# A change to a kernel

A Trainium2 kernel in raw Bass. Each change is traced through the code before it is run; then its result is given, and at the end why.

## The inputs

From the reference program:

~~~python
D_MODEL = 1024
BATCH = 1
SEQ = 256
DEPTH = 1
SSD_EXPAND = 2
SSD_INNER = SSD_EXPAND * D_MODEL
SSD_HEAD_DIM = 64
SSD_HEADS = SSD_INNER // SSD_HEAD_DIM
SSD_GROUPS = 4
SSD_STATE = 128
SSD_CONV = 4
SSD_CHUNK = 128
XBC_WIDTH = SSD_INNER + 2 * SSD_GROUPS * SSD_STATE
DIFF_HEADS = 8
DIFF_HEAD_DIM = D_MODEL // (2 * DIFF_HEADS)
DIFF_V_DIM = 2 * DIFF_HEAD_DIM
DIFF_WIDTH = DIFF_HEADS * DIFF_V_DIM
Q_BLOCK = 128
REL_BUCKETS = 32
REL_MAX_DIST = 128
MEM_LEN = 256
MEM_HEADS = 4
MEM_HEAD_DIM = D_MODEL // MEM_HEADS
N_EXPERTS = 64
TOP_K = 8
N_EXPERT_GROUPS = 8
TOP_GROUPS = 4
EXPERT_FF = 256
SHARED_FF = 256
ROUTED_SCALE = 2.5
DN_ALPHA = (2.0 * DEPTH) ** 0.25
DN_BETA = (8.0 * DEPTH) ** -0.25
NORM_EPS = 1e-5
IN_WIDTH = SSD_INNER + XBC_WIDTH + SSD_HEADS + 3 * DIFF_WIDTH + 2 * D_MODEL
kernel_name = "hybrid_ssd_diffattn_moe_deepnorm"
~~~

The reference program's inputs, by name, type and shape:

~~~text
x: float32 [1, 256, 1024]
mem: float32 [1, 256, 1024]
w_in: float32 [1, 1024, 10272]
conv_w: float32 [1, 4, 3072]
conv_b: float32 [1, 3072]
dt_bias: float32 [1, 32]
a_log: float32 [1, 32]
d_skip: float32 [1, 32]
ssd_norm_g: float32 [1, 2048]
lambda_q1: float32 [1, 64]
lambda_k1: float32 [1, 64]
lambda_q2: float32 [1, 64]
lambda_k2: float32 [1, 64]
subln_g: float32 [1, 128]
rel_bias: float32 [32, 8]
w_ssd_br: float32 [1, 2048, 1024]
w_diff_br: float32 [1, 1024, 1024]
w_mix_out: float32 [1, 1024, 1024]
ln1_g: float32 [1, 1024]
ln1_b: float32 [1, 1024]
w_cq: float32 [1, 1024, 1024]
w_ckv: float32 [1, 1024, 2048]
w_co: float32 [1, 1024, 1024]
ln2_g: float32 [1, 1024]
ln2_b: float32 [1, 1024]
w_router: float32 [1, 1024, 64]
router_bias: float32 [1, 64]
w_exp_gu: float32 [1, 64, 1024, 512]
w_exp_down: float32 [1, 64, 256, 1024]
w_sh_gu: float32 [1, 1024, 512]
w_sh_down: float32 [1, 256, 1024]
ln3_g: float32 [1, 1024]
ln3_b: float32 [1, 1024]
~~~

## The kernel

This version passes the check below. Parts that the changes do not touch are left out, as marked.

~~~python
import math
from contextlib import ExitStack
import numpy as np
import concourse.bass as bass
from concourse import mybir
F32 = mybir.dt.float32
F32R = mybir.dt.float32r
I32 = mybir.dt.int32
ALU = mybir.AluOpType
ACT = mybir.ActivationFunctionType
AX = mybir.AxisListType
P = 128
SEQ = 256
TB = SEQ // P
D = 1024
KB = D // P
INNER = 2048
SSD_HEADS = 32
HEAD = 64
GROUPS = 4
# ... lines 21 to 23 left out
NXB = XBC // P
XS_BLOCKS = INNER // P
DIFF_HEADS = 8
# ... lines 27 to 41 left out
EPS = 1e-5
LAM_INIT = 0.8 - 0.6 * math.exp(0.0)
SUBLN_SCALE = 1.0 - LAM_INIT
MASKED = -1.0e30
TILE = 4096
# ... lines 47 to 70 left out
C_ID, C_TRI, C_STRICT, C_ONES, C_IOTA = 0, 128, 256, 384, 512
# ... lines 72 to 75 left out
C_SSDG = C_CONVB + NXB
C_DSKIP = C_SSDG + XS_BLOCKS
C_SUBLN = C_DSKIP + XS_BLOCKS
# ... lines 79 to 85 left out
def out_index(kind, k=0):
    return OUT0[kind] + k
# ... lines 88 to 92 left out
def layer_kernel(nc, small, rows, lnp, xT_in, memT_in, x_in, wdense, wstream, wshd, out):
    ctx = ExitStack()
    with ctx:
        def sb(name, shape, offset, dt=F32):
            return nc.alloc_sbuf_tensor_at(name, shape, dt, offset=offset)
        def sem(name):
            return ctx.enter_context(nc.semaphore(name))
        KIB = 1024
# ... lines 101 to 115 left out
        exp_alog = tiny("exp_alog", [P, SSD_HEADS])
# ... lines 117 to 155 left out
        G = A + 8 * KIB
        FR = G + 8 * KIB
        E = FR + 8 * KIB
        C = E + 16 * KIB
        Z = C + 16 * KIB
        H = Z + 16 * KIB
        L = H + 16 * KIB
        SL3 = RING0 + 3 * 16 * KIB
        SL4 = SL3 + 16 * KIB
# ... lines 165 to 168 left out
        MEM = RING0 + 40 * KIB
# ... lines 170 to 176 left out
        rel = sb("rel", [P, DIFF_HEADS, SEQ], G)
        rel_flipped = sb("rel_flipped", [P, DIFF_HEADS, SEQ], H)
        ln1 = sb("ln1", [P, 2, D], Z + 8 * KIB)
        ln2 = sb("ln2", [P, 2, D], G)
        v = sb("v", [P, TB, D], FR)
        qT = sb("qT", [P, DIFF_HEADS, SEQ], E)
        kT = sb("kT", [P, DIFF_HEADS, SEQ], E + 8 * KIB)
        oT = qT
        oT_r = (sb("oT_hi", [P, DIFF_HEADS, SEQ], C, F32R), sb("oT_lo", [P, DIFF_HEADS, SEQ], E, F32R))
        xsdt = sb("xsdt", [P, TB, INNER], C)
        sqd = sb("sqd", [P, DIFF_HEADS, SEQ], C)
        xres = sb("xres", [P, TB, D], C + 8 * KIB)
        z = sb("z", [P, XS_BLOCKS, SEQ], Z)
        gt = sb("gt", [P, 2 * KB, SEQ], H)
        xc = sb("xc", [P, NXB, SEQ], SL4)
        yT_r = (sb("yT_hi", [P, XS_BLOCKS, SEQ], Z, F32R), sb("yT_lo", [P, XS_BLOCKS, SEQ], SL4, F32R))
        cbm = sb("cbm", [P, GROUPS, 3 * P], SL4 + XS_BLOCKS * KIB)
        memT = sb("memT", [P, KB, SEQ], MEM)
        memT_r = (sb("memT_hi", [P, KB, SEQ], G, F32R), sb("memT_lo", [P, KB, SEQ], MEM, F32R))
# ... lines 196 to 198 left out
        dec = sb("dec", [P, TB, 4, P], SL3)
        a_tri = [sb(f"a_tri_{n}", [P, TB, 4, P], SL3 + (4 + 7 * i) * KIB, F32R) for i, n in enumerate(("hi", "lo"))]
        bds = sb("bds", [P, 384], SL3)
        PADDED = SEQ + CONV - 1
        xpad = sb("xpad", [P, 4, PADDED], SL3 + 8 * KIB)
        acc = sb("acc", [P, 2, SEQ], SL3 + 8 * KIB + 4160)
# ... lines 205 to 211 stand in the diff
        qcT = sb("qcT", [P, KB, SEQ], Z + 8 * KIB)
        pc = sb("pc", [P, MEM_HEADS, TB, SEQ], H)
        pcT = sb("pcT", [P, MEM_HEADS, TB, SEQ], H + 8 * KIB)
        ocT_r = (sb("ocT_hi", [P, KB, SEQ], A, F32R), sb("ocT_lo", [P, KB, SEQ], Z, F32R))
# ... lines 216 to 253 left out
        W = [ctx.enter_context(nc.psum_tensor(f"work{i}", [P, 512], F32)) for i in range(4)]
        ident = cs[:, C_ID:C_ID + P]
# ... lines 256 to 258 left out
        ones = cs[:, C_ONES:C_ONES + P]
# ... lines 260 to 265 left out
        ssd_g = cs[:, C_SSDG:C_SSDG + XS_BLOCKS]
        d_skip = cs[:, C_DSKIP:C_DSKIP + XS_BLOCKS]
        subln = cs[:, C_SUBLN:C_SUBLN + 1]
# ... lines 269 to 271 left out
        rel_scratch = nc.dram_tensor("rel_scratch", [DIFF_HEADS, 384], F32, kind="Internal").ap()
# ... lines 273 to 293 left out
        seg_mm = sem("seg_mm")
        logit_mm = sem("logit_mm")
        y_mm = sem("y_mm")
        off_mm = sem("off_mm")
# ... lines 298 to 303 stand in the diff
        cav_mm = sem("cav_mm")
        score_mm = sem("score_mm")
        scoreT_mm = sem("scoreT_mm")
        hsT_mm = sem("hsT_mm")
# ... lines 308 to 328 left out
        attnT_cp = sem("attnT_cp")
        av_cp = sem("av_cp")
        z_silu = sem("z_silu")
        squared = sem("squared")
        gate_sig = sem("gate_sig")
        rms_sqrt = sem("rms_sqrt")
# ... lines 335 to 368 left out
        xs_cp = sem("xs_cp")
        amax_done = sem("amax_done")
        masked_dec = sem("masked_dec")
        attn_done = sem("attn_done")
# ... lines 373 to 379 stand in the diff
        ln_var = sem("ln_var")
        ln_done = sem("ln_done")
        cmax_done = sem("cmax_done")
        cprob_done = sem("cprob_done")
# ... lines 384 to 403 left out
        def two_blocks(bank):
            return bank[:].rearrange("p (b s) -> p b s", b=2)
# ... lines 406 to 410 left out
        def _(sp):
# ... lines 412 to 420 left out
            def expert_half(place, x, half):
                cols = slice(half * (TILE // 2), (half + 1) * (TILE // 2))
                sp.dma_start(places[place][half], wstream[x][:, cols]).then_inc(expert_ld[place][half], 16)
# ... lines 424 to 437 left out
            for m in range(RAW_TILES, CHUNK0["cvb"] // 2):
                dense_tile(m)
                if m == 7:
                    sp.wait_ge(rel_cp, 1)
                    sp.dma_start(rel_scratch, bds[0:DIFF_HEADS, :]).then_inc(rel_ld, 16)
                if m == 8:
                    sp.wait_ge(rel_ld, 16)
                    sp.dma_start(rel_flipped[:],
                                 bass.AP(rel_scratch.tensor, 0, [[1, P], [384, DIFF_HEADS], [1, SEQ]])
# ... lines 447 to 449 left out
            for m in range(CHUNK0["cvb"] // 2, CHUNK0["co"] // 2 + RAW_TILES):
# ... lines 451 to 457 left out
            sp.wait_ge(proj_ready, out_index("cvb", 3) + 1)
# ... lines 459 to 497 left out
        def _(pool):
            def decays(i):
                for t in range(TB):
# ... lines 501 to 504 left out
                    for dst, a in zip(a_tri, a_r):
                        nc.gpsimd.tensor_tensor(dst[:, t], tri.unsqueeze(1).to_broadcast([P, 4, P]),
                                                a[:, t, 4 * i:4 * i + 4].bitcast(F32).unsqueeze(2
                                                    ).to_broadcast([P, 4, P]), ALU.mult).then_inc(gdec_done, 1)
# ... lines 509 to 521 left out
            pool.wait_ge(y_mm, XS_BLOCKS // 2)
            pool.wait_ge(off_mm, XS_BLOCKS // 2)
            pool.wait_ge(xend_done, XS_BLOCKS // 2)
            pool.dma_start(xres[:], x_in).then_inc(xres_ld, 16)
            pool.wait_ge(proj_ready, out_index("ssd", KB - 1) + 1)
            pool.dma_start(ln1[:], lnp[0:1].rearrange("a b d -> (a b) d").partition_broadcast(P)).then_inc(ln_ld, 16)
            pool.wait_ge(proj_ready, out_index("cvb", 3) + 1)
# ... lines 529 to 534 left out
            nc.gpsimd.tensor_tensor(xres[:, 1, :], xres[:, 1, :], ln2[:, 1, :], ALU.add).then_inc(norm_pool, 1)
# ... lines 536 to 544 left out
        def _(act):
# ... lines 546 to 560 left out
            def leave_tokens(kind, k, dst, col0=0, then_round=True):
                c = col0 + k // TB * SEQ
                leave(kind, k, dst[:, k % TB, c:c + SEQ], then_round=then_round)
# ... lines 564 to 574 left out
            for b in range(NXB):
# ... lines 576 to 580 left out
                if b == 8:
# ... lines 582 to 584 left out
                    nc.scalar.activation(exp_alog[:], row[:, R_ALOG:R_ALOG + SSD_HEADS], ACT.Exp
# ... lines 586 to 588 left out
            for h in range(DIFF_HEADS):
# ... lines 590 to 603 left out
            for k in range(8):
                leave_tokens("v", k, v)
            for i in range(8):
# ... lines 607 to 618 left out
                for j in range(2):
                    leave(kind, k0 + j, dst[:, k0 + j, :])
                    if i == 7:
                        act.wait_ge(memT_ld, 16)
                        nc.scalar.activation(memT_r[0][:, 4 * j:4 * j + 4, :], memT[:, 4 * j:4 * j + 4, :], ACT.Copy
                                             ).then_inc(mem_rounded, 1)
                act.wait_ge(off_mm, i + 1)
                if i >= 1:
                    act.wait_ge(y_done, i)
# ... lines 628 to 632 left out
                nc.scalar.activation(attnT[:], W[0][:, 0:384], ACT.Copy).then_inc(attnT_cp, 1)
# ... lines 634 to 636 left out
                nc.scalar.activation(oT[:, i, :], W[1][:, 0:SEQ], ACT.Copy).then_inc(av_cp, 1)
                round_chunks(out_index(kind, k0 + 3))
            def squares_of_y(g):
                act.wait_ge(yz_done, g + 1)
                nc.scalar.activation(z[:, 4 * g:4 * g + 4, :], xc[:, 4 * g:4 * g + 4, :], ACT.Square
                                     ).then_inc(squared, 1)
            act.wait_ge(av_cp, DIFF_HEADS)
            for k in range(4):
                nc.scalar.activation(sqd[:, 2 * k:2 * k + 2, :], oT[:, 2 * k:2 * k + 2, :], ACT.Square
                                     ).then_inc(squared, 1)
            act.wait_ge(act_took, taken_count(out_index("z", 15)))
# ... lines 648 to 673 stand in the diff
                round_chunks(out_index("diff", (g + 2) % 4))
            for g in range(GROUPS):
                act.wait_ge(yT_done, 4 * g + 4)
                nc.scalar.activation(yT_r[0][:, 4 * g:4 * g + 4, :], xc[:, 4 * g:4 * g + 4, :], ACT.Copy
                                     ).then_inc(yT_rounded, 1)
                round_chunks(out_index("diff", 4 + g))
            for k in range(KB):
# ... lines 681 to 686 stand in the diff
                for t in range(TB):
                    act.wait_ge(ln_var, TB * which + t + 1)
                    nc.scalar.activation(rstd[:, t:t + 1], rvar[:, t:t + 1], ACT.Sqrt).then_inc(ln_sqrt, 1)
            def turned(dst, t):
                for k in (2 * t, 2 * t + 1):
                    act.wait_ge(xt_mm, k + 1)
                    nc.scalar.activation(dst[:, 4 * (k % 2):4 * (k % 2) + 4, k // 2 * P:(k // 2 + 1) * P],
# ... lines 694 to 701 stand in the diff
            leave_tokens("cvb", 3, vc, 512)
            for k in range(KB):
                leave("cq", k, qcT[:, k, :], scale=(D // MEM_HEADS) ** -0.5)
            for h in range(MEM_HEADS):
# ... lines 706 to 711 left out
                act.wait_ge(cpT_mm, h + 1)
                nc.scalar.activation(pcT[:, h], W[h][:].rearrange("p (k q) -> p k q", k=2), ACT.Copy
                                     ).then_inc(cpT_cp, 1)
            for h in range(MEM_HEADS):
# ... lines 716 to 721 stand in the diff
            for t in range(TB):
                act.wait_ge(xt_mm, 4 + 2 * t + 1)
                for k in range(4):
                    nc.scalar.activation(x2T[:, k, t * P:(t + 1) * P], W[2 * t][:, k * P:(k + 1) * P], ACT.Identity,
# ... lines 726 to 745 left out
            nc.scalar.activation(ident_r[:], ident, ACT.Copy).then_inc(hsT_cp, 1)
# ... lines 747 to 784 left out
            nc.scalar.activation(rstd[:, 0:1], rvar[:, 0:1], ACT.Sqrt).then_inc(ln_sqrt, 1)
# ... lines 786 to 791 left out
            step(nc.scalar.activation(half_square[:, 1:2], half_square[:, 1:2], ACT.Copy, scale=1.0 / D, bias=EPS))
            nc.scalar.activation(half_var[:, 0:1], half_square[:, 0:1], ACT.Sqrt, scale=1.0 / D,
                                 bias=half_square[:, 1:2]).then_inc(ln_sqrt, 1)
        @block.vector
        def _(ve):
            steps = [0]
            def link(ins):
                steps[0] += 1
                ins.then_inc(dve, 1)
                ve.wait_ge(dve, steps[0])
            tt = nc.vector.tensor_tensor
            ts = nc.vector.tensor_scalar
            stt = nc.vector.scalar_tensor_tensor
            split = [N_PLAIN]
            def chunk_rests(n):
                while split[0] < N_SPLIT and (split[0] < ROUNDED or DONE[split[0] - ROUNDED] <= n + 1):
                    q = split[0]
                    ve.wait_ge(w_rounded, q + 1 - N_PLAIN)
                    tt(w_lo[:, q % 6, :], raw[:, q % 6, :], w_hi[:, q % ROUNDED, :].bitcast(F32), ALU.subtract
                       ).then_inc(w_rest, 1)
                    split[0] += 1
# ... lines 813 to 819 left out
            def small_parameters():
                ve.wait_ge(small_in, 48)
                ve.wait_ge(rel_mm, 1)
                nc.vector.tensor_copy(bds[0:DIFF_HEADS, :], W[0][0:DIFF_HEADS, 0:384]).then_inc(rel_cp, 1)
                for k in range(2):
                    q = R_LAM + 128 * k
                    link(tt(lam_tmp[:], row[:, q:q + 64], row[:, q + 64:q + 128], ALU.mult))
                    nc.vector.tensor_reduce(lam_d[:, k:k + 1], lam_tmp[:], AX.X, ALU.add).then_inc(lam_dots, 1)
# ... lines 828 to 864 left out
            for c in (11, 9, 7, 5, 3, 1):
                link(tt(e, e, s2, ALU.mult))
                link(ts(e, e, 1.0 / c, None, ALU.add))
            chunk_rests(out_index("q", 2))
            link(tt(e, e, s, ALU.mult))
            link(ts(u, u, 0.0, None, ALU.max))
            link(stt(dt_v[:], e, 2.0, u, ALU.mult, ALU.add))
            tt(a_v[:], dt_v[:], exp_alog[:].unsqueeze(1).to_broadcast([P, TB, SSD_HEADS]), ALU.mult
# ... lines 873 to 877 left out
            chunk_rests(out_index("k", 6))
            ve.wait_ge(cb_mm, GROUPS)
            for g in range(GROUPS):
                bank = W[(1 + g) % 4]
                tt(cbm[:, g].rearrange("p (a l) -> p a l", a=3)[:, 0:3:2, :],
                   bank[:, 0:384].rearrange("p (a l) -> p a l", a=3)[:, 0:3:2, :],
                   tri.unsqueeze(1).to_broadcast([P, 2, P]), ALU.mult).then_inc(cb_cp, 1)
                nc.vector.tensor_copy(cbm[:, g, P:2 * P], bank[:, P:2 * P]).then_inc(cb_cp, 1)
            for k in range(8):
                t, quad = k // 4, k % 4
                if quad == 0:
                    chunk_rests(out_index("k", 7) if t == 0 else out_index("v", 0))
                ve.wait_ge(xs_mm, k + 1)
                tt(xsdt[:, t, quad * 512:(quad + 1) * 512].rearrange("p (h e) -> p h e", h=8),
                   W[(1 + k) % 4][:].rearrange("p (h e) -> p h e", h=8),
                   dt_v[:, t, quad * 8:(quad + 1) * 8].unsqueeze(2).to_broadcast([P, 8, HEAD]), ALU.mult
                   ).then_inc(xs_cp, 1)
            chunk_rests(out_index("v", 5))
            ve.wait_ge(flip_cp, 4)
            for i in range(8):
# ... lines 898 to 900 left out
                for m in range(2):
                    o = m * 384
                    for c, (o2, w, r0) in enumerate(((0, P, P), (P, SEQ, 0))):
                        ins = nc.vector.tensor_tensor_reduce(
                            lg[:, o + o2:o + o2 + w], W[m][:, o2:o2 + w], rel[:, i, r0:r0 + w], 1.0, -3.0e38,
                            ALU.add, ALU.max, a_max[:, 2 * m + c:2 * m + c + 1])
                        link(ins)
                ts(a_neg[:], a_max[:], -1.0, None, ALU.mult).then_inc(amax_done, 1)
                for t in range(TB):
                    ve.wait_ge(seg_exp, 2 * i + t + 1)
                    tt(dec[:, t], dec[:, t],
                       cbm[:, i // 2, 2 * t * P:(2 * t + 1) * P].unsqueeze(1).to_broadcast([P, 4, P]), ALU.mult
                       ).then_inc(masked_dec, 1)
                n = out_index("z", 4 * i)
                chunk_rests(n - 1)
                ve.wait_ge(prob_exp, 4 * i + 4)
                link(nc.vector.reciprocal(a_rcp[:], a_sum[:]))
                link(ts(a_rcp[:, 2:4], a_rcp[:, 2:4], neg_lam[:, 0:1], None, ALU.mult))
                ts(lg[:, 384:512], lg[:, 384:512], a_rcp[:, 2:3], None, ALU.mult)
                link(ts(lg[:, 512:768], lg[:, 512:768], a_rcp[:, 3:4], None, ALU.mult))
                stt(attn[:, 0:P], lg[:, 0:P], a_rcp[:, 0:1], lg[:, 384:512], ALU.mult, ALU.add)
                stt(attn[:, P:384], lg[:, P:384], a_rcp[:, 1:2], lg[:, 512:768], ALU.mult, ALU.add
                    ).then_inc(attn_done, 1)
                if i == 7:
                    for g in range(2):
                        ve.wait_ge(mem_rounded, g + 1)
                        tt(memT_r[1][:, 4 * g:4 * g + 4, :], memT[:, 4 * g:4 * g + 4, :],
                           memT_r[0][:, 4 * g:4 * g + 4, :].bitcast(F32), ALU.subtract).then_inc(mem_rest, 1)
                chunk_rests(n)
                ve.wait_ge(y_mm, i + 1)
                for j in range(2):
                    b = 2 * i + j
                    link(stt(xc[:, b, :], xc[:, b, :], d_skip[:, b:b + 1], W[2][:, j * SEQ:(j + 1) * SEQ],
                             ALU.mult, ALU.add))
                ve.wait_ge(fac_exp, i + 1)
                link(tt(yo[:], W[3][:, 0:SEQ].rearrange("p (b l) -> p b l", b=2), fac[:], ALU.mult))
                tt(xc[:, 2 * i:2 * i + 2, P:SEQ], xc[:, 2 * i:2 * i + 2, P:SEQ], yo[:], ALU.add).then_inc(y_done, 1)
                chunk_rests(n + 1)
            chunk_rests(out_index("gate", 15))
            for g in range(GROUPS):
                ve.wait_ge(z_silu, g + 1)
                ve.wait_ge(y_done, 2 * g + 2)
# ... lines 943 to 983 stand in the diff
                ve.wait_ge(proj_ready, n + 1)
                ve.wait_ge(gate_sig, k // 4 + 1)
                tt(mixT[:, k, :], S[n % 4][:, 0:SEQ], gt[:, KB + k, :], ALU.mult).then_inc(dve_took, 1)
                if k < GROUPS - 1:
                    scale_y(k + 1)
                if k >= GROUPS:
                    g = k - GROUPS
                    ve.wait_ge(yT_rounded, g + 1)
                    tt(yT_r[1][:, 4 * g:4 * g + 4, :], xc[:, 4 * g:4 * g + 4, :],
                       yT_r[0][:, 4 * g:4 * g + 4, :].bitcast(F32), ALU.subtract).then_inc(yT_rest, 1)
                chunk_rests(n)
            for k in range(KB):
# ... lines 996 to 1000 left out
                tt(mixT[:, k, :], mixT[:, k, :], gt[:, k, :], ALU.add).then_inc(mix_done, 1)
# ... lines 1002 to 1004 left out
                chunk_rests(n)
            def variance(t, pieces):
                link(nc.vector.bn_aggr(mv[:, t, :], bn[:, t, 0:pieces].rearrange("p c s -> p (c s)")))
                ts(neg_mean[:, t:t + 1], mv[:, t, 0:1], -1.0, None, ALU.mult)
                link(ts(rvar[:, t:t + 1], mv[:, t, 1:2], EPS, None, ALU.add))
                nc.vector.reciprocal(rvar[:, t:t + 1], rvar[:, t:t + 1]).then_inc(ln_var, 1)
            def add_output(kind, before_last=None):
                for k in range(8):
# ... lines 1013 to 1018 left out
                    stt(part, part, ALPHA, S[n % 4][:, 0:SEQ], ALU.mult, ALU.add).then_inc(dve_took, 1)
                    ve.wait_ge(dve_took, taken_count(n))
                    ins = nc.vector.bn_stats(bn[:, t, c, :], part)
                    if c == 3:
                        link(ins)
                        variance(t, 4)
                    chunk_rests(n)
# ... lines 1026 to 1045 stand in the diff
                part = (slice(None), slice(4 * (k % 2), 4 * (k % 2) + 4), slice(k // 2 * P, (k // 2 + 1) * P))
                tt(x1T_r[1][part], W[k][:].rearrange("p (b t) -> p b t", b=4), x1T_r[0][part].bitcast(F32),
                   ALU.subtract).then_inc(xt_rest, 1)
                if k == 1:
                    chunk_rests(out_index("cvb", 1))
            chunk_rests(out_index("cvb", 3))
            chunk_rests(out_index("cq", 7))
            def cross_probabilities(h):
                ve.wait_ge(cprob_exp, TB * h + TB)
                link(nc.vector.reciprocal(c_rcp[:, h, :], c_sum[:, h, :]))
                for t in range(TB):
                    ts(pc[:, h, t, :], pc[:, h, t, :], c_rcp[:, h, t:t + 1], None, ALU.mult).then_inc(cprob_done, 1)
# ... lines 1058 to 1071 left out
            for t in range(TB):
                ve.wait_ge(xt_mm, 4 + 2 * t + 2)
                for k in range(4, KB):
                    ts(x2T[:, k, t * P:(t + 1) * P], W[2 * t + 1][:, (k - 4) * P:(k - 3) * P], ln2_g[:, k:k + 1],
                       ln2_b[:, k:k + 1], ALU.mult, ALU.add).then_inc(x2T_dve, 1)
# ... lines 1077 to 1085 left out
            link(tt(choice[:], turned_scores, row[:, R_RB:R_RB + EXPERTS].unsqueeze(1).to_broadcast([P, TB, EXPERTS]),
                    ALU.add))
# ... lines 1088 to 1092 left out
            link(tt(gsc[:], max8[:, :, :, 0], max8[:, :, :, 1], ALU.add))
            other = gsc[:].unsqueeze(2).to_broadcast([P, TB, EGROUPS, EGROUPS])
            own = gsc[:].unsqueeze(3).to_broadcast([P, TB, EGROUPS, EGROUPS])
# ... lines 1096 to 1099 left out
            link(tt(gcmp[:], gcmp[:], geq[:], ALU.add))
            link(nc.vector.tensor_reduce(goff[:], gcmp[:], AX.X, ALU.add))
            link(ts(gmask[:], goff[:], TOP_GROUPS - 0.5, None, ALU.is_lt))
            link(ts(goff[:], gmask[:], -MASKED, MASKED, ALU.mult, ALU.add))
            for t in range(TB):
                by_group = masked[:, t].rearrange("p (g e) -> p g e", g=EGROUPS)
                link(tt(by_group, choice[:, t].rearrange("p (g e) -> p g e", g=EGROUPS),
                        gmask[:, t].unsqueeze(2).to_broadcast([P, EGROUPS, 8]), ALU.mult))
                link(tt(by_group, by_group, goff[:, t].unsqueeze(2).to_broadcast([P, EGROUPS, 8]), ALU.add))
# ... lines 1109 to 1111 left out
            ts(sel[:], choice[:], -MASKED, None, ALU.is_gt).then_inc(sel_done, 1)
            ve.wait_ge(sel_done, 1)
            link(tt(gates_e[:], scores[:], sel[:], ALU.mult))
            link(nc.vector.tensor_reduce(w_sum[:], gates_e[:], AX.X, ALU.add))
            link(nc.vector.reciprocal(w_rcp[:], w_sum[:]))
            for t in range(TB):
                link(ts(gates_e[:, t, :], gates_e[:, t, :], w_rcp[:, t:t + 1], ROUTED_SCALE, ALU.mult, ALU.mult))
# ... lines 1119 to 1129 left out
            tt(zero_r[:], ones, ones, ALU.subtract).then_inc(onehot_done, 1)
# ... lines 1131 to 1150 left out
            cur, width = 0, 1
            while width < EXTRA:
# ... lines 1153 to 1155 left out
                cur, width = 1 - cur, 2 * width
# ... lines 1157 to 1219 left out
            for t in range(TB):
                if t:
                    ve.wait_ge(ln_sqrt, 2 * TB + 2)
                for c in range(2):
                    cols = slice(c * 512, (c + 1) * 512)
# ... lines 1225 to 1234 left out
        def _(pe):
            mm = nc.tensor.matmul
# ... lines 1237 to 1268 left out
            def token_major(kind, k, act_r, midway=None, ready=None):
                n = out_index(kind, k)
                q, t = CHUNK0[kind] + k // TB * 2, k % TB
                bank_free(n)
                if t == 0:
                    chunk_here(q)
                    chunk_here(q + 1)
                for kb in range(KB):
                    if kb == 4 and midway is not None:
                        midway()
                    if ready is not None:
                        pe.wait_ge(ready[0], kb // ready[1] + 1)
                    rows, cols = slice(t * P, (t + 1) * P), kb % 4
                    if q < N_SPLIT:
                        w_h, w_l = chunk(q + kb // 4, SEQ)
                        parts = ((act_r[0], w_h), (act_r[1], w_h), (act_r[0], w_l))
                    else:
                        parts = ((act_r, raw[:, (q + kb // 4) % 6, :].rearrange("p (k c) -> p k c", c=SEQ)),)
                    for j, (a, w) in enumerate(parts):
                        last = mm(S[n % 4][:, 0:SEQ], a[:, kb, rows], w[:, cols, :], start=(kb + j == 0),
                                  stop=(kb == KB - 1 and j == len(parts) - 1))
                last.then_inc(proj_ready, 1)
# ... lines 1291 to 1320 left out
            for k in range(4):
                mm(W[k][:], flip, rel_flipped[:, 2 * k:2 * k + 2, :], start=True, stop=True).then_inc(flip_mm, 1)
            feature_major("k", 6, xT_r)
            pe.wait_ge(flip_cp, 4)
            mm(W[0][:, 0:SSD_HEADS], strict, a_v[:, 0, :], start=True, stop=True).then_inc(end_mm, 1)
            pe.wait_ge(conv_silu, NXB)
            for g in range(GROUPS):
                if g == 3:
                    pe.wait_ge(small_exp, 4)
                bank = W[(1 + g) % 4]
                bT, cT = xc[:, XS_BLOCKS + g, :], xc[:, XS_BLOCKS + GROUPS + g, :]
                mm(bank[:, 0:SEQ], bT[:, 0:P], cT, start=True, stop=True)
                mm(bank[:, SEQ:384], bT[:, P:SEQ], cT[:, P:SEQ], start=True, stop=True).then_inc(cb_mm, 1)
            feature_major("k", 7, xT_r)
            for k in range(8):
                t, quad = k // 4, k % 4
                if k == 4:
                    token_major("v", 0, xT_r)
# ... lines 1339 to 1342 left out
                for j in range(4):
                    last = nc.tensor.transpose(W[(1 + k) % 4][:, j * P:(j + 1) * P],
                                               xc[:, 4 * quad + j, t * P:(t + 1) * P], ident)
                last.then_inc(xs_mm, 1)
            for k in range(1, 8):
                token_major("v", k, xT_r)
            for i in range(8):
                for t in range(TB):
# ... lines 1351 to 1353 left out
                    else:
                        pe.wait_ge(y_done, i)
                    for j in range(2):
                        last = mm(W[2 + t][:], strict_r[:], a_tri[j][:, t].rearrange("p h l -> p (h l)"),
                                  start=(j == 0), stop=(j == 1))
                    last.then_inc(seg_mm, 1)
                if i >= 1:
                    pe.wait_ge(attnT_cp, i)
                    pe.wait_ge(av_cp, i)
                if i == 0:
                    pe.wait_ge(act_took, taken_count(out_index("k", 7)))
                for q0, q1 in ((0, P), (P, SEQ)):
                    for m in range(2):
                        r = slice(HEAD * m, HEAD * m + HEAD)
                        last = mm(W[m][:, q0:q0 + q1], qT[r, i, q0:q1], kT[r, i, 0:q1], start=True, stop=True)
# ... lines 1369 to 1374 left out
                for j in range(2):
                    for t in range(TB):
                        for h in range(2):
                            c = 256 * i + P * j + HEAD * h
                            last = mm(W[2][HEAD * h:HEAD * h + HEAD, j * SEQ + t * P:j * SEQ + (t + 1) * P],
# ... lines 1380 to 1382 left out
                for j in range(2):
                    mm(W[3][:, j * P:(j + 1) * P], xend[:, 2 * j:2 * j + 2, :].rearrange("p h e -> p (h e)"),
                       cbm[:, i // 2, P:2 * P], start=True, stop=True)
                for j in range(2):
                    for h in range(2):
                        a_h = a_v[:, 1, 4 * i + 2 * j + h:4 * i + 2 * j + h + 1].to_broadcast([P, HEAD])
                        last = mm(W[3][HEAD * h:HEAD * h + HEAD, SEQ + j * P:SEQ + (j + 1) * P], a_h, tri,
# ... lines 1390 to 1392 left out
                for j in range(3):
                    last = nc.tensor.transpose(W[0][:, j * P:(j + 1) * P], attn[:, j * P:(j + 1) * P], ident)
# ... lines 1395 to 1398 left out
                    pe.wait_ge(act_took, taken_count(out_index("v", 7)))
                pe.wait_ge(attnT_cp, i + 1)
                mm(W[1][:, 0:SEQ], v[:, 0, i * P:(i + 1) * P], attnT[:, 0:SEQ], start=True, stop=False,
# ... lines 1402 to 1431 stand in the diff
                feature_major("ssd", k, yT_r, chunks=2, ready=(yT_rest, 0) if k == 0 else None)
            for k in range(8):
                token_major("mix", k, mixT_r, ready=(mixT_rest, 1) if k == 0 else None)
            def turn(t):
                for c in range(2):
                    for j in range(4):
                        last = nc.tensor.transpose(W[2 * t + c][:, j * P:(j + 1) * P],
# ... lines 1439 to 1448 stand in the diff
            token_major("cvb", 3, memT_r)
            for k in range(KB):
                feature_major("cq", k, x1T_r, ready=(xt_rest, 2) if k == 0 else None)
            for h in range(MEM_HEADS):
                pe.wait_ge(act_took, taken_count(out_index("cq", 2 * h + 1)))
                for t in range(TB):
                    for c in range(2):
                        last = mm(W[h][:, t * SEQ:(t + 1) * SEQ], qcT[:, 2 * h + c, t * P:(t + 1) * P],
                                  kcT[:, 2 * h + c, :], start=(c == 0), stop=(c == 1))
                last.then_inc(clog_mm, 1)
            for h in range(MEM_HEADS):
                pe.wait_ge(cprob_done, TB * (h + 1))
                for kb in range(2):
                    for t in range(TB):
                        last = nc.tensor.transpose(W[h][:, kb * SEQ + t * P:kb * SEQ + (t + 1) * P],
                                                   pc[:, h, t, kb * P:(kb + 1) * P], ident)
                last.then_inc(cpT_mm, 1)
            for h in range(MEM_HEADS):
                pe.wait_ge(cpT_cp, h + 1)
                for c in range(2):
                    for kb in range(2):
                        last = mm(W[h][:, c * SEQ:(c + 1) * SEQ], vc[:, kb, (2 * h + c) * P:(2 * h + c + 1) * P],
                                  pcT[:, h, kb, :], start=(kb == 0), stop=(kb == 1))
                last.then_inc(cav_mm, 1)
            for k in range(8):
                token_major("co", k, ocT_r, ready=(cav_rest, 2) if k == 0 else None)
# ... lines 1475 to 1481 left out
            for kb in range(KB):
                last = mm(W[0][0:EXPERTS, 0:SEQ], w_router[:, kb, :], x2T[:, kb, :], start=(kb == 0),
                          stop=(kb == KB - 1))
            last.then_inc(score_mm, 1)
            def turn_scores():
                pe.wait_ge(score_sig, 1)
                for t in range(TB):
                    last = nc.tensor.transpose(W[0][:, SEQ + t * EXPERTS:SEQ + (t + 1) * EXPERTS],
                                               scoresT[0:EXPERTS, t * P:(t + 1) * P], ident[0:EXPERTS, 0:EXPERTS])
                last.then_inc(scoreT_mm, 1)
            token_major("sh", 0, x2T, midway=turn_scores)
            token_major("sh", 1, x2T)
            token_major("sh", 2, x2T)
            pe.wait_ge(sel_done, 1)
            mm(W[2][:, 0:EXPERTS], tri, sel[:, 0, :], start=True, stop=True)
            mm(W[2][:, EXPERTS:2 * EXPERTS], ones, sel[:, 0, :], start=True, stop=False)
            mm(W[2][:, EXPERTS:2 * EXPERTS], tri, sel[:, 1, :], start=False, stop=True)
            mm(W[2][:, 2 * EXPERTS:3 * EXPERTS], ones, sel[:, 0, :], start=True, stop=False)
            mm(W[2][:, 2 * EXPERTS:3 * EXPERTS], ones, sel[:, 1, :], start=False, stop=True).then_inc(rank_mm, 1)
            token_major("sh", 3, x2T)
            def turn_shared(t):
                pe.wait_ge(sh_done, t + 1)
                for c in range(2):
                    last = nc.tensor.transpose(W[1][:, t * SEQ + c * P:t * SEQ + (c + 1) * P],
                                               hh[:, c * P:(c + 1) * P], ident)
                last.then_inc(hsT_mm, 1)
            def gather(block, bank, buf, done):
                parts = [(x, t) for t in range(TB) for x in (x2h, x2l)]
                for b in range(2):
                    for k, (x, t) in enumerate(parts):
                        last = mm(bank[:, b * SEQ:(b + 1) * SEQ], x[:, t, (block + b) * P:(block + b + 1) * P],
# ... lines 1513 to 1585 left out
            def expert_pairs(i):
                for jj in range(ROUND):
                    buf, col = jj // 2 % 2, (jj % 2) * P
# ... lines 1589 to 1679 left out
    def tiles(w, cols, kbs=KB):
# ... lines 1681 to 1731 left out
~~~

## The check

Each version is built for the chip and then run in the instruction-level simulator with its race detector on. The run must end, and the outputs must be finite and agree with the reference within bounds. A version can fail by a data race, a semaphore race, a deadlock, NaN or inf, wrong values, a read of memory that it has not written, or a refusal by the build. The simulator fills memory that was never written with NaN and refuses most reads of bytes that still belong to an earlier tile.

## Change 1, to the kernel above

~~~diff
--- before.py
+++ after.py
@@ -205,7 +205,8 @@
         fac = sb("fac", [P, 2, P], SL3 + 8 * KIB)
         yo = sb("yo", [P, 2, P], SL3 + 9 * KIB)
         xend = sb("xend", [P, 4, HEAD], SL3 + 10 * KIB)
-        rms = sb("rms", [P, 8, 512], SL3)
+        rms = sb("rms", [P, 2 * DIFF_HEADS + 2 * GROUPS], SL3)
+        rms_cols = (slice(0, 2 * DIFF_HEADS), slice(2 * DIFF_HEADS, 2 * DIFF_HEADS + 2 * GROUPS))
         kcT = sb("kcT", [P, KB, SEQ], E + 8 * KIB)
         vc = sb("vc", [P, TB, D], FR)
         x1T_r = (sb("x1T_hi", [P, KB, SEQ], A, F32R), sb("x1T_lo", [P, KB, SEQ], Z, F32R))
@@ -298,6 +299,7 @@
         attnT_mm = sem("attnT_mm")
         av_mm = sem("av_mm")
         ssq_mm = sem("ssq_mm")
+        rms_mm = sem("rms_mm")
         xt_mm = sem("xt_mm")
         clog_mm = sem("clog_mm")
         cpT_mm = sem("cpT_mm")
@@ -373,7 +375,6 @@
         y_done = sem("y_done")
         yz_done = sem("yz_done")
         rms_rcp = sem("rms_rcp")
-        ssq_took = sem("ssq_took")
         yT_done = sem("yT_done")
         oT_done = sem("oT_done")
         mix_done = sem("mix_done")
@@ -648,26 +649,25 @@
             for g in range(GROUPS):
                 nc.scalar.activation(z[:, 4 * g:4 * g + 4, :], z[:, 4 * g:4 * g + 4, :], ACT.Silu).then_inc(z_silu, 1)
                 leave("ck", g, kcT[:, g, :])
+            def root(branch):
+                cols = rms_cols[branch]
+                act.wait_ge(rms_rcp, branch + 1)
+                nc.scalar.activation(rms[:, cols], rms[:, cols], ACT.Sqrt).then_inc(rms_sqrt, 1)
             for k in range(GROUPS):
                 squares_of_y(k)
                 leave("ck", GROUPS + k, kcT[:, GROUPS + k, :])
-            def root(k):
-                w = 512 if k < GROUPS else SEQ
-                act.wait_ge(rms_rcp, k + 1)
-                nc.scalar.activation(rms[:, k, 0:w], rms[:, k, 0:w], ACT.Sqrt).then_inc(rms_sqrt, 1)
-            for k in range(GROUPS):
-                root(k)
+                if k == 0:
+                    root(0)
             for g in range(2):
                 act.wait_ge(oT_done, 4 * g + 4)
                 nc.scalar.activation(oT_r[0][:, 4 * g:4 * g + 4, :], oT[:, 4 * g:4 * g + 4, :], ACT.Copy
                                      ).then_inc(oT_rounded, 1)
             leave_tokens("cv", 0, vc)
             leave_tokens("cv", 1, vc)
+            root(1)
             leave_tokens("cv", 2, vc)
             leave_tokens("cv", 3, vc)
             act.wait_ge(act_took, taken_count(out_index("gate", 15)))
-            for k in range(GROUPS):
-                root(GROUPS + k)
             for g in (2, 3, 0, 1):
                 nc.scalar.activation(gt[:, 4 * g:4 * g + 4, :], gt[:, 4 * g:4 * g + 4, :], ACT.Sigmoid
                                      ).then_inc(gate_sig, 1)
@@ -681,6 +681,7 @@
                 act.wait_ge(mix_done, k + 1)
                 nc.scalar.activation(mixT_r[0][:, k, :], mixT[:, k, :], ACT.Copy).then_inc(mixT_rounded, 1)
                 round_chunks(out_index("ssd", k))
+            nc.scalar.activation(exp_alog[:, 0:1], ones[:, 0:1], ACT.Sqrt)
             for k in range(8):
                 round_chunks(out_index("mix", k))
             def norm_sqrt(which):
@@ -694,8 +695,8 @@
                                          W[k][:].rearrange("p (b t) -> p b t", b=4), ACT.Copy).then_inc(xt_cp, 1)
             norm_sqrt(0)
             leave_tokens("cvb", 0, vc, 512)
+            leave_tokens("cvb", 1, vc, 512)
             turned(x1T_r[0], 0)
-            leave_tokens("cvb", 1, vc, 512)
             leave_tokens("cvb", 2, vc, 512, then_round=False)
             turned(x1T_r[0], 1)
             round_chunks(out_index("cvb", 2))
@@ -716,6 +717,7 @@
                 act.wait_ge(cav_mm, h + 1)
                 nc.scalar.activation(ocT_r[0][:, 2 * h:2 * h + 2, :], W[h][:].rearrange("p (k q) -> p k q", k=2), ACT.Copy
                                      ).then_inc(cav_cp, 1)
+            nc.scalar.activation(exp_alog[:, 0:1], ones[:, 0:1], ACT.Sqrt)
             for k in range(8):
                 round_chunks(out_index("co", k))
             norm_sqrt(1)
@@ -943,41 +945,34 @@
                 tt(xc[:, 4 * g:4 * g + 4, :], xc[:, 4 * g:4 * g + 4, :], z[:, 4 * g:4 * g + 4, :], ALU.mult
                    ).then_inc(yz_done, 1)
                 chunk_rests(out_index("ck", g))
-            def mean_squares(k):
-                w, width, factor = (512, P, SUBLN_SCALE ** 2) if k < GROUPS else (SEQ, INNER // GROUPS, 1.0)
-                ve.wait_ge(ssq_mm, k + 1)
-                ts(rms[:, k, 0:w], W[k % 4][:, 0:w], 1.0 / width / factor, EPS / factor, ALU.mult, ALU.add
-                   ).then_inc(ssq_took, 1)
-            def invert(k):
-                w = 512 if k < GROUPS else SEQ
-                ve.wait_ge(ssq_took, k + 1)
-                nc.vector.reciprocal(rms[:, k, 0:w], rms[:, k, 0:w]).then_inc(rms_rcp, 1)
+            def inverse_rms(branch):
+                width, factor = ((P, SUBLN_SCALE ** 2), (INNER // GROUPS, 1.0))[branch]
+                cols = rms_cols[branch]
+                ve.wait_ge(ssq_mm, branch + 1)
+                link(ts(rms[:, cols], W[branch][:, cols], 1.0 / width / factor, EPS / factor, ALU.mult, ALU.add))
+                nc.vector.reciprocal(rms[:, cols], rms[:, cols]).then_inc(rms_rcp, 1)
+            inverse_rms(0)
+            chunk_rests(out_index("ck", 5))
             for k in range(GROUPS):
-                mean_squares(k)
-            for k in range(GROUPS):
-                invert(k)
-                chunk_rests(out_index("ck", 4 + k))
-            for k in range(GROUPS):
-                ve.wait_ge(rms_sqrt, k + 1)
+                ve.wait_ge(rms_mm, k + 1)
                 for j in range(2):
                     h = 2 * k + j
-                    stt(oT[:, h, :], oT[:, h, :], subln, rms[:, k, j * SEQ:(j + 1) * SEQ], ALU.mult, ALU.mult
+                    stt(oT[:, h, :], oT[:, h, :], subln, W[(k + 1) % 4][:, j * SEQ:(j + 1) * SEQ], ALU.mult, ALU.mult
                         ).then_inc(oT_done, 1)
+            chunk_rests(out_index("ck", 7))
             for g in range(2):
                 ve.wait_ge(oT_rounded, g + 1)
                 tt(oT_r[1][:, 4 * g:4 * g + 4, :], oT[:, 4 * g:4 * g + 4, :],
                    oT_r[0][:, 4 * g:4 * g + 4, :].bitcast(F32), ALU.subtract).then_inc(oT_rest, 1)
+            inverse_rms(1)
             chunk_rests(out_index("cv", 1))
-            for k in range(GROUPS):
-                mean_squares(GROUPS + k)
-                invert(GROUPS + k)
             chunk_rests(out_index("cv", 3))
             ve.wait_ge(yz_done, GROUPS)
             def scale_y(g):
-                ve.wait_ge(rms_sqrt, GROUPS + g + 1)
+                ve.wait_ge(rms_mm, GROUPS + g + 1)
                 for b in range(4 * g, 4 * g + 4):
-                    stt(xc[:, b, :], xc[:, b, :], ssd_g[:, b:b + 1], rms[:, GROUPS + g, 0:SEQ], ALU.mult, ALU.mult
-                        ).then_inc(yT_done, 1)
+                    stt(xc[:, b, :], xc[:, b, :], ssd_g[:, b:b + 1], W[2 + g // 2][:, g % 2 * SEQ:(g % 2 + 1) * SEQ],
+                        ALU.mult, ALU.mult).then_inc(yT_done, 1)
             scale_y(0)
             for k in range(KB):
                 n = out_index("diff", k)
@@ -1026,20 +1021,23 @@
             def normalise(which, t):
                 ve.wait_ge(ln_sqrt, TB * which + t + 1)
                 return ts(xres[:, t, :], xres[:, t, :], mv[:, t, 0:1], rstd[:, t:t + 1], ALU.subtract, ALU.mult)
-            def normalise_in_two(t, weights):
+            def subtract_mean(t, weights):
                 link(stt(xres[:, t, :], xres[:, t, :], neg_mean[:, t:t + 1], weights[:, 0, :], ALU.add, ALU.mult))
+            def scale_and_bias(t, weights):
                 ve.wait_ge(ln_sqrt, t + 1)
                 stt(xres[:, t, :], xres[:, t, :], rstd[:, t:t + 1], weights[:, 1, :], ALU.mult, ALU.add
                     ).then_inc(ln_done, 1)
             def first_norm_begun():
                 ve.wait_ge(ln_ld, 16)
-                normalise_in_two(0, ln1)
+                subtract_mean(0, ln1)
             def gain_bias(t, weights):
                 link(tt(xres[:, t, :], xres[:, t, :], weights[:, 0, :], ALU.mult))
                 tt(xres[:, t, :], xres[:, t, :], weights[:, 1, :], ALU.add).then_inc(ln_done, 1)
             ve.wait_ge(xres_ld, 16)
             add_output("mix", before_last=first_norm_begun)
-            normalise_in_two(1, ln1)
+            scale_and_bias(0, ln1)
+            subtract_mean(1, ln1)
+            scale_and_bias(1, ln1)
             chunk_rests(out_index("cvb", 0))
             for k in range(4):
                 ve.wait_ge(xt_cp, k + 1)
@@ -1402,30 +1400,50 @@
                    skip_group_check=True)
                 mm(W[1][:, P:SEQ], v[:, 1, i * P:(i + 1) * P], attnT[:, SEQ:384], start=False, stop=True,
                    skip_group_check=True).then_inc(av_mm, 1)
-            def sums_of_squares(k):
-                pe.wait_ge(squared, k + 1)
-                if k < GROUPS:
-                    if k == 0:
-                        pe.wait_ge(attnT_cp, 8)
-                        pe.wait_ge(av_cp, 8)
-                        pe.wait_ge(y_done, 8)
-                    last = mm(W[k][:], ones, sqd[:, 2 * k:2 * k + 2, :], start=True, stop=True)
+            def sums_of_squares(branch):
+                if branch == 0:
+                    pe.wait_ge(squared, GROUPS)
+                    pe.wait_ge(attnT_cp, 8)
+                    for h in range(DIFF_HEADS):
+                        for t in range(TB):
+                            last = mm(W[0][:, TB * h + t:TB * h + t + 1], sqd[:, h, t * P:(t + 1) * P], ones[:, 0:1],
+                                      start=True, stop=True)
                 else:
-                    g = k - GROUPS
-                    pe.wait_ge(ssq_took, g + 1)
-                    for j in range(4):
-                        last = mm(W[g][:, 0:SEQ], ones, z[:, 4 * g + j, :], start=(j == 0), stop=(j == 3))
+                    pe.wait_ge(squared, 2 * GROUPS)
+                    pe.wait_ge(oT_done, 2)
+                    for g in range(GROUPS):
+                        for t in range(TB):
+                            c = 2 * DIFF_HEADS + TB * g + t
+                            for j in range(4):
+                                last = mm(W[1][:, c:c + 1], z[:, 4 * g + j, t * P:(t + 1) * P], ones[:, 0:1],
+                                          start=(j == 0), stop=(j == 3))
                 last.then_inc(ssq_mm, 1)
+            def spread(bank, col, c):
+                for t in range(TB):
+                    last = mm(bank[:, col + t * P:col + (t + 1) * P], rms[:, c + t:c + t + 1].to_broadcast([P, P]), ident,
+                              start=True, stop=True)
+                return last
             pe.wait_ge(mem_rest, 2)
             for k in range(8):
                 feature_major("ck", k, memT_r)
                 if k == 3:
-                    for g in range(GROUPS):
-                        sums_of_squares(g)
-            for g in range(GROUPS):
-                sums_of_squares(GROUPS + g)
+                    sums_of_squares(0)
+                if k == 5:
+                    pe.wait_ge(rms_sqrt, 1)
+                    pe.wait_ge(av_cp, 8)
+                    pe.wait_ge(y_done, 8)
+                    for h in range(DIFF_HEADS):
+                        last = spread(W[(h // 2 + 1) % 4], h % 2 * SEQ, TB * h)
+                        if h % 2:
+                            last.then_inc(rms_mm, 1)
+            sums_of_squares(1)
             for k in range(4):
                 token_major("cv", k, memT_r)
+                if k == 2:
+                    pe.wait_ge(rms_sqrt, 2)
+                    pe.wait_ge(oT_done, 6)
+                    for g in range(GROUPS):
+                        spread(W[2 + g // 2], g % 2 * SEQ, 2 * DIFF_HEADS + TB * g).then_inc(rms_mm, 1)
             for k in range(KB):
                 feature_major("diff", k, oT_r, ready=(oT_rest, 0) if k == 0 else None)
             for k in range(KB):
@@ -1439,10 +1457,10 @@
                                                    xres[:, t, (4 * c + j) * P:(4 * c + j + 1) * P], ident)
                     last.then_inc(xt_mm, 1)
             token_major("cvb", 0, memT_r)
-            pe.wait_ge(rms_rcp, 2 * GROUPS)
+            token_major("cvb", 1, memT_r)
+            pe.wait_ge(yT_done, XS_BLOCKS)
             pe.wait_ge(ln_done, 1)
             turn(0)
-            token_major("cvb", 1, memT_r)
             token_major("cvb", 2, memT_r)
             pe.wait_ge(ln_done, 2)
             turn(1)
~~~

### Trace

1. Diff, in order.
   - `rms` shrinks to [P, 24] at SL3, with `rms_cols` 0:16 and 16:24.
   - Semaphore `rms_mm` is added and `ssq_took` removed.
   - ACT: `root(0)` follows the leave of ck4, and `root(1)` follows cv1. Two dummy Sqrt instructions write `exp_alog[:, 0:1]`. The leave of cvb1 moves before `turned(.., 0)`.
   - DVE: `inverse_rms` replaces `mean_squares`/`invert`. The oT and xc scalings read W banks. `normalise_in_two` is split.
   - PE: squares are summed into columns of W[0] and W[1], and `spread` broadcasts rms into W banks. cvb1 goes before `turn(0)`, whose wait becomes yT_done 16.

2. Arithmetic of the sums. `mm(W[0][:, 2h+t], sqd[:, h, tP:], ones[:, 0:1])` computes lhsT.T @ rhs, which gives the token sum on partition = token. h=0,t=0 fills column 0 and h=7,t=1 fills column 15, matching cols 0:16. Branch 1 uses c = 16+2g+t, so 16..23 in W[1], and DVE reads `W[1][:, 16:24]`. Each four-step group finishes before the next `start=True` clears the bank's bits, so no open partial sum is lost. Factors and EPS match the removed code.

3. `spread`: the stationary operand is a step-0 broadcast of an fp32 [P,1] column and the moving operand is `ident`, so out[m,n] = rms[n]. The feature rows all receive the token's value. The printed `a_h ... to_broadcast([P, HEAD])` is the same operand form in a matmul. The h pairs go to W[1], W[2], W[3], W[0], and DVE reads `W[(k + 1) % 4]` for k=0..3, which agrees. The `stt` instructions have one PSUM tensor input each, which is legal for VectorE.

4. Is `rms` memory free when first written? SL3 held `dec`. PE's last use of `dec` is bounded by y_mm 8, which DVE awaited at i=7. Only 96 bytes are used, below `a_tri` at +4 KiB. DVE writes the affine result under `link`, then the reciprocal increments rms_rcp. ACT waits for that, and PE waits rms_sqrt. Every column is written before it is read.

5. W[0] under `sums_of_squares(0)`: it dropped y_done and av_cp. W[0]'s last reader is ACT's attnT copy, covered by attnT_cp 8. The logits were read by DVE before `attn_done`. The dropped waits concern W[1..3], and they reappear at k == 5: `av_cp, 8` and `y_done, 8`. The spread into W[0] comes after rms_sqrt 1, hence after DVE read the sums.

6. W[1] under `sums_of_squares(1)`: DVE's k=0 pair read it, and `oT_done, 2` covers both reads. Spreads into W[2] and W[3] wait oT_done 6, covering k=1 (3,4) and k=2 (5,6).

7. Could the two spreads sharing a bank collide with a reader? g=0 writes W[2][:, 0:256] and raises rms_mm to 5, then g=1 writes W[2][:, 256:512] with no wait, while `scale_y(0)` needs only 5. The Trainium skill's PSUM page says two engines on one bank and quadrant collide even at disjoint columns, so this order matters. DVE reaches `scale_y(0)` only after `chunk_rests(out_index("cv", 3))`. That call waits `w_rounded` for every chunk whose slot predecessor has DONE ≤ cv3+1, including the successors of the chunks cv2 and cv3 consume. Such a chunk can be rounded into `w_hi[q % ROUNDED]` only once PE has finished cv3. PE issues cv3 after all four spreads and matmuls complete in order. Rounding continues into diff, ssd and mix, as ACT's `round_chunks` calls show, so such chunks exist. The body of `round_chunks` and the value of ROUNDED are left out; the passing slot reuse requires that wait. On that footing the bank is quiet.

8. At k == 5 each bank's two halves are written before its single increment (`if h % 2`), so the oT reads start on a finished bank.

9. Deadlock around the first root. ACT: squares_of_y(0), ck4, then rms_rcp 1. DVE gives it after ssq_mm 1, which PE raises after ck3 with squared 4, already issued by ACT. DVE's preceding `chunk_rests(ck3)` needs at most rounding from leaves at or before ck4, and these precede `root(0)`. PE after ck5 waits rms_sqrt 1, and its weights for ck5 were split earlier. DVE's `chunk_rests(ck5)` may need PE past ck5 and ACT up to ck6; neither waits on later DVE work. The cycle does not form.

10. Second root. PE raises ssq_mm 2 before cv0, needing squared 8 and oT_done 2. ACT waits oT_done 8, then does cv0 and cv1, then rms_rcp 2. DVE runs `inverse_rms(1)` before `chunk_rests(cv1)`. PE waits rms_sqrt 2 after cv2, and ACT's `root(1)` precedes its leave of cv2. Weights for cv2 come from `chunk_rests(out_index("ck", 7))`, before `inverse_rms(1)` and independent of cv2. This also advances.

11. Overlaid SBUF. oT_hi at C overwrites `sqd`, but ACT's write follows oT_done, rms_mm, rms_sqrt and ssq_mm 1. yT_hi at Z overwrites the squares in `z`, but yT_done follows rms_mm 5, which follows ssq_mm 2. xc is changed in place after ACT's squares through the same chain.

12. `turn(0)` into W[0] and W[1]: the last W[0] reader is oT k=3, covered because ACT's `oT_rounded` follows oT_done 8 and PE's diff waits oT_rest. W[1]'s last reader, `inverse_rms(1)`, precedes rms_sqrt 2. W[2] and W[3] are read by scale_y up to yT_done 16, the new wait, before `turn(1)`. The removed `rms_rcp, 8` would never be met now; no printed waiter above 2 remains.

13. cvb1 before `turn(0)`: it uses the chunks cvb0 brought. ACT leaves cvb1 before waiting xt_mm, matching PE's order. DVE takes ln_sqrt 1 and 2, both from `norm_sqrt(0)`, which ACT runs before those leaves; ln_var 2 is raised inside `add_output`, before `scale_and_bias(0)`. xres is linked between halves, and t=0 and t=1 use separate columns.

14. Dummy Sqrts: `exp_alog` was read by DVE for `a_v` long before ACT's later waits on DVE, such as yz_done. Between the two dummy writes ACT waits `cav_mm`, which PE raises only after waiting `cpT_cp`, an increment of ACT's work after the first dummy, so the two dummy writes stay in order. `ones` is loaded constant data, value 1, so no NaN arises. No printed later reader of exp_alog exists.

15. Weighing: no printed line yields a fault. The riskiest access is PE's g=1 spread into W[2] beside `scale_y(0)`; `chunk_rests(out_index("cv", 3))` closes it through slot reuse. What remains is hidden waiters and that closure's hidden half. The forecast is a pass.

Verdict before the run: it passes the check (chance of passing: 83 in 100).

### Result

The version passed the check. It also gave the right result on a Trainium2 chip.

## Why change 1 passed

A near version deadlocked:

~~~text
DeadlockException: Deadlock detected!
simulate(): machine quiescent with 9 timeline(s) still parked — deadlock:
  Core 0: PE waits for ACT, ACT waits for PE.
  The program has branches, so an instruction said to be still to come may never run.
  Core 0: PE is stuck at I-6560 (EventSemaphore, just before kernel.py:1423): rms_sqrt (Sem180) is 1 and must be >= 2. ACT I-1676 (Activation, kernel.py:655) would add 1, but comes 7 instructions after I-1665, where ACT is stuck.
[cut]
~~~

From that version to this one:

~~~diff
--- before.py
+++ after.py
@@ -665,8 +665,8 @@
             leave_tokens("cv", 0, vc)
             leave_tokens("cv", 1, vc)
+            root(1)
             leave_tokens("cv", 2, vc)
             leave_tokens("cv", 3, vc)
             act.wait_ge(act_took, taken_count(out_index("gate", 15)))
-            root(1)
             for g in (2, 3, 0, 1):
                 nc.scalar.activation(gt[:, 4 * g:4 * g + 4, :], gt[:, 4 * g:4 * g + 4, :], ACT.Sigmoid
@@ -965,6 +965,6 @@
                 tt(oT_r[1][:, 4 * g:4 * g + 4, :], oT[:, 4 * g:4 * g + 4, :],
                    oT_r[0][:, 4 * g:4 * g + 4, :].bitcast(F32), ALU.subtract).then_inc(oT_rest, 1)
+            inverse_rms(1)
             chunk_rests(out_index("cv", 1))
-            inverse_rms(1)
             chunk_rests(out_index("cv", 3))
             ve.wait_ge(yz_done, GROUPS)
@@ -1440,5 +1440,5 @@
             for k in range(4):
                 token_major("cv", k, memT_r)
-                if k == 1:
+                if k == 2:
                     pe.wait_ge(rms_sqrt, 2)
                     pe.wait_ge(oT_done, 6)
~~~

The place most likely to break was the second normalisation's handshake across PE, ACT and DVE. PE runs `token_major("cv", k, memT_r)` and, at `k == 2`, waits `pe.wait_ge(rms_sqrt, 2)`. ACT can supply that second increment because `root(1)` stands after the leave of cv1, which needs only cv0 and cv1 from PE. DVE's `inverse_rms(1)`, which raises `rms_rcp` to 2, needs `ssq_mm` at 2, and PE raises that before any cv chunk.

The near version waited at `k == 1` and ran `root(1)` after the leaves of cv2 and cv3 and the `gate` wait. PE stopped before issuing cv2. The message shows `rms_sqrt (Sem180) is 1 and must be >= 2`. The increment, ACT I-1676, comes 7 instructions after I-1665, where ACT was stuck. I-1665 is likely the wait for cv2's output; the message names only that PE and ACT wait on each other.

The rule comes from the code: on one queue, an increment must not stand behind a wait that only the waiting engine's later work can meet. Moving `root(1)` ahead of the leave of cv2 breaks the cycle. Moving only the PE wait to `k == 2` would leave ACT waiting for cv3 (not run). The DVE move puts `inverse_rms(1)` ahead of `chunk_rests(out_index("cv", 1))`; whether it was needed is not run.

The trace in hindsight. Step 10 decided it: it placed `root(1)` before the leave of cv2 and PE's wait after cv2, with `ssq_mm` reaching 2 before cv0. Step 7 rested on left-out lines: the body of `round_chunks` and the value of ROUNDED. The pass shows that the simulator found no race between the g=1 spread into W[2] and `scale_y(0)`, without proving that the weight-slot reuse orders them. The correct chip result is a separate run and does not prove an ordering either. Step 9 assumed where weight rounding falls around `root(0)`; the completed run settles that no deadlock arises there. Step 15 ranked the shared bank above this handshake, though step 10 had already closed the handshake.

To carry over. When a change makes one engine wait for another's result in the middle of a series of chunks, list the waits that stand before the increment on the supplying queue, and check that none needs a chunk the waiting engine issues only afterwards.
